# A change to a kernel

A Trainium2 kernel in raw Bass. Each change is traced through the code before it is run; then its result is given, and at the end why.

## The inputs

From the reference program:

~~~python
D_MODEL = 1024
BATCH = 1
SEQ = 256
DEPTH = 1
D_MIX = D_MODEL
D_CONV = D_MIX // 2
CONV_GROUPS = 8
D_GLA = D_MIX - D_CONV
GLA_HEADS = 4
HEAD_V = D_GLA // GLA_HEADS
HEAD_K = HEAD_V // 2
D_GLA_K = GLA_HEADS * HEAD_K
GATE_RANK = 16
GATE_NORMALIZER = 16.0
CHUNK = 64
D_FF = 2816
CONV_WIDTH = 3
EPS = 1e-6
SPLIT_SIZES = (D_CONV, D_CONV, D_CONV,
               D_GLA_K, D_GLA_K, D_GLA, D_GLA,
               GATE_RANK, GATE_RANK)
D_IN = sum(SPLIT_SIZES)
QBLK = 128
P_DIM = 256
MLA_HEADS = 8
Q_LORA = 256
KV_LORA = 128
NOPE_D = 64
ROPE_D = 32
V_D = 64
ROPE_THETA = 10000.0
ML_HEADS = 4
ML_HD = 128
ML_W = ML_HEADS * ML_HD
CONV_K = 4
MIX_W = MLA_HEADS * V_D + ML_W
IN_W = Q_LORA + KV_LORA + ROPE_D + ML_W + ML_W + ML_HEADS + ML_HEADS
N_GROUPS = 4
EXPERTS_PER_GROUP = 8
N_EXPERTS = N_GROUPS * EXPERTS_PER_GROUP
TOP_K = 2
D_EXPERT = 256
MOE_BLK = 128
_drawn_inputs = setup_inputs
def setup_inputs(seed=0):
    out = dict(first_inputs(seed))
    for name, value in second_inputs(seed + 1).items():
        if name != "x":
            out[name + "_2"] = value
    return out
def setup_inputs(seed=0):
    import zlib
    import numpy as np
    out = dict(_drawn_inputs(seed))
    spreads = {}
    factors = {'gate_bias_fwd': 2.871,
     'gate_bias_bwd': 2.804,
     'q_norm_g_2': 8.0,
     'kv_norm_g_2': 7.984,
     'conv_b_2': 3.882,
     'b_igate_2': 64.0,
     'mh_norm_g_2': 13.791,
     'ml_skip_2': 24.863,
     'b_router_group_2': 64.0,
     'b_router_expert_2': 42.057,
     'norm_ple_g_2': 64.0,
     'norm_ffn_g_2': 6.189}
    for name, (base, spread) in spreads.items():
        noise = np.random.default_rng([zlib.crc32(name.encode()), seed]).standard_normal(out[name].shape)
        drawn = base * np.exp(spread * noise) if base else spread * noise
        out[name] = jnp.asarray(drawn.astype(out[name].dtype))
    for name, factor in factors.items():
        out[name] = (out[name] * factor).astype(out[name].dtype)
    return out
~~~

## The kernel

This version passes the check below. Parts that the changes do not touch are left out, as marked.

~~~python
from contextlib import ExitStack
import numpy as np
import concourse.bass as bass
from concourse import mybir
F32 = mybir.dt.float32
F32R = mybir.dt.float32r
BF16 = mybir.dt.bfloat16
I32 = mybir.dt.int32
ALU = mybir.AluOpType
ACT = mybir.ActivationFunctionType
AX = mybir.AxisListType.X
P = 128
# ... lines 13 to 34 left out
N_EXP, N_GRP, EPG, F_EXP = 32, 4, 8, 256
COLS = 4
CAP = P // COLS
NGRP8 = N_EXP // COLS
MAXR = SEQ // CAP
UPC, DNC = 4, 2
CPG = UPC + DNC
NCHUNK = NGRP8 * CPG
# ... lines 43 to 50 left out
def build(nc, a, out):
    with ExitStack() as ctx:
# ... lines 53 to 94 left out
        def sig(name):
            name = shared[name][0] if name in shared else name
            if name not in sems:
                sems[name] = ctx.enter_context(nc.semaphore(name))
            return sems[name]
# ... lines 100 to 170 left out
        on = tmp
# ... lines 172 to 206 left out
        PTOK = off[0] - 512
# ... lines 208 to 294 left out
        TEMP = off[0]
# ... lines 296 to 321 left out
        Yl = [rounded(f"slots_low{half}", arena_at, word, 512) for half, word in enumerate((PTOK, TEMP))]
# ... lines 323 to 415 left out
        def _(sp):
# ... lines 417 to 504 left out
            sp.wait_ge(sig("rounds_ready"), 1)
            for n in range(RING, NITEM):
                g, j = divmod(n - RING, CPG)
                if j == 0:
                    ends = sp.value_load(rint[0:1, 8 + g:9 + g], min_val=1, max_val=NGRP8 * MAXR)
# ... lines 510 to 517 left out
                elif n == NCHUNK:
                    sp.dma_start(ring(n)[:, 0:UNIT // 2], w_moe[NGRP8 - 1, CPG - 1][:, 0:UNIT // 2]).then_inc(sig("last_landed"), 16)
                    sp.dma_start(ring(n)[:, UNIT // 2:UNIT], w_moe[NGRP8 - 1, CPG - 1][:, UNIT // 2:UNIT])\
# ... lines 521 to 534 left out
        def _(pool):
# ... lines 536 to 551 left out
            pool.wait_ge(sig("mask_cut"), 2)
            pool.affine_select(out=mask2[:, :, 0:CH], in_=mask2[:, :, 0:CH], compare_op=ALU.is_ge, fill=0.0,
                               base=CH - 1, pattern=[[0, 2], [0, CH]], channel_multiplier=-1).then_inc(sig("mask_cut"), 1)
            pool.affine_select(out=mask2[:, :, CH:P], in_=mask2[:, :, CH:P], compare_op=ALU.is_ge, fill=0.0,
                               base=-CH, pattern=[[0, 2], [0, CH]], channel_multiplier=1).then_inc(sig("mask_cut"), 1)
            pool.wait_ge(sig("dense_high"), 1)
            pool.tensor_tensor(piece(panel_hl(0)[1], 0, 0), piece(panel(0), 0, 0),
                               piece(panel_hl(0)[0], 0, 0).bitcast(F32), ALU.subtract).then_inc(sig("q_low"), 1)
            pool.wait_ge(sig("q_low"), 1)
            pool.wait_ge(sig("x_ready"), 2)
            n = 0
            for t, v in ((sel4.bitcast(F32), 0.0), (picked, 0.0), (ustrict, 1.0), (quarter[:, 0, :], 0.0), (quarter[:, 1, :], 0.25)):
                pool.memset(t, v).then_inc(sig("cleared2"), 1)
                n += 1
                pool.wait_ge(sig("cleared2"), n)
            for i in range(ROPE // 2):
                inv = float(np.float32(1.0) / np.float32(np.float32(THETA) ** (np.float32(2 * i) / np.float32(ROPE))))
                pool.memset(invf[:, i:i + 1], inv).then_inc(sig("cleared2"), 1)
                n += 1
                pool.wait_ge(sig("cleared2"), n)
            pool.iota(iot0, pattern=[[1, SEQ + CAP + 1]], base=0, channel_multiplier=0,
                      allow_small_or_imprecise_dtypes=True).then_inc(sig("cleared2"), 1)
            pool.wait_ge(sig("cleared2"), n + 1)
            pool.affine_select(out=picked[0:4], in_=picked[0:4], compare_op=ALU.not_equal, fill=-1.0, base=0,
                               pattern=[[-1, 4], [0, P]], channel_multiplier=1).then_inc(sig("const2"), 1)
            pool.wait_ge(sig("const2"), 1)
            pool.tensor_copy(sel4[0:4], picked[0:4]).then_inc(sig("const2"), 1)
            pool.tensor_copy(sel4[32:36], picked[0:4]).then_inc(sig("const2"), 1)
            pool.wait_ge(sig("const2"), 3)
            pool.memset(cmask, 0.0).then_inc(sig("const2"), 1)
            pool.wait_ge(sig("const2"), 4)
            pool.memset(onesr[0:4], 1.0).then_inc(sig("const2"), 1)
            pool.wait_ge(sig("const2"), 5)
            pool.affine_select(out=cmask[:, 0:P], in_=cmask[:, 0:P], compare_op=ALU.is_ge, fill=NEG, base=0,
                               pattern=[[1, P]], channel_multiplier=-1).then_inc(sig("const2"), 1)
            pool.wait_ge(sig("const2"), 6)
            pool.affine_select(out=ustrict, in_=ustrict, compare_op=ALU.is_gt, fill=0.0, base=0,
                               pattern=[[1, P]], channel_multiplier=-1).then_inc(sig("const2"), 1)
            pool.wait_ge(sig("const2"), 7)
            pool.tensor_copy(counts[:, 0:P], ustrict).then_inc(sig("const2"), 1)
            pool.wait_ge(sig("const2"), 8)
            pool.memset(counts[:, P:2 * P], 1.0).then_inc(sig("const2"), 1)
            pool.wait_ge(sig("const2"), 9)
            pool.wait_ge(sig("up_low"), (NPAIR - 1) * 4)
            pool.memset(mrow[0:1, 0:CH], 1.0).then_inc(sig("mask_built"), 1)
            pool.memset(mrow[0:1, CH:P], 0.0).then_inc(sig("mask_built"), 1)
            pool.memset(mrow[0:1, P:3 * P], NEG).then_inc(sig("mask_built"), 1)
            pool.wait_ge(sig("down_high"), 2 * (NPAIR - 1) + 1)
            pool.tensor_tensor(last_dn[1][0], DN[0][:, 0], last_dn[0][0].bitcast(F32), ALU.subtract).then_inc(sig("last_low"), 1)
            pool.wait_ge(sig("last_low"), at("last_low", 1))
            pool.wait_ge(sig("mlp_done"), 1)
            pool.memset(xmT[:, :, 0:3], 0.0).then_inc(sig("edges_ready"), 1)
            pool.wait_ge(sig("edges_ready"), 1)
            pool.memset(vext[:, :, :, 128:129], 1.0).then_inc(sig("edges_ready"), 1)
            pool.memset(v2[:, :, :, VD:VD + 1], 1.0).then_inc(sig("edges_ready"), 1)
            pool.memset(maxima.bitcast(F32), 0.0).then_inc(sig("edges_ready"), 1)
            pool.wait_ge(sig("edges_ready"), 4)
            pool.wait_ge(sig("conv2_late"), at("conv2_late", 2))
            def lower_wo(n):
                h, q = WO_PARTS[n]
                o = (slice(None), slice(2 * q, 2 * q + 2))
                pool.wait_ge(sig("dense_high"), 32 + 8 + n + 1)
                pool.tensor_tensor(wo_low[h][o], PAN[4 + h][o], wo_part(h, q).bitcast(F32), ALU.subtract).then_inc(sig("dense_rest"), 1)
                pool.wait_ge(sig("dense_rest"), 4 + n + 1)
            for n in range(4):
                lower_wo(n)
            pool.wait_ge(sig("dense_high"), 32 + 8 + 8)
            lower_wo(4)
            lower_wo(5)
            pool.wait_ge(sig("qk_done"), 4)
            pool.tensor_tensor(xcT[:], xcT[:], szT[:], ALU.mult).then_inc(sig("gates_folded"), 1)
            pool.wait_ge(sig("gates_folded"), 1)
            pool.tensor_tensor(xcT[:], xcT[:], par_c("ml_skip_2", 0, 4).unsqueeze(2).broadcast_to([P, 4, SEQ]), ALU.mult)                .then_inc(sig("gates_folded"), 1)
            pool.tensor_tensor(szT[:], szT[:], par_c("mh_norm_g_2", 0, 4).unsqueeze(2).broadcast_to([P, 4, SEQ]), ALU.mult)                .then_inc(sig("gates_folded"), 1)
            pool.wait_ge(sig("gates_folded"), 3)
            lower_wo(6)
            lower_wo(7)
            pool.wait_ge(sig("y2_late"), at("y2_late", 1))
            pool.memset(Yp.bitcast(F32), 0.0).then_inc(sig("step_clear"), 1)
            pool.wait_ge(sig("step_clear"), 1)
# ... lines 632 to 642 stand in the diff
                pool.tensor_tensor(stat[:, 22 + b:23 + b], small[:, 38 + b:39 + b], minus_half, ALU.pow).then_inc(sig("ms_ready"), 1)
        @block.scalar
        def _(act):
            def link(ins, count=[0]):
                count[0] += 1
                ins.then_inc(sig("act_chain"), 1)
                act.wait_ge(sig("act_chain"), count[0])
            act.dma_start(prow[0:NROW, :], a["rows"]).then_inc(sig("rows_landed"), 16)
            act.dma_start(frow3, a["conv_ffn"][0].rearrange("t (r c) -> r t c", c=P)).then_inc(sig("frow_landed"), 16)
            def norm(r, halves=range(TB)):
                for b in halves:
                    if r == 0:
                        act.wait_ge(sig(f"x{b}_landed"), 16)
                    else:
                        act.wait_ge(sig("x_ready"), 2 * (r - 1) + b + 1)
                    link(act.activation(junk[:], x_tok[:, b, :], ACT.Square, scale=D ** -0.5,
                                        accum_out=stat[:, 4 * r + b:4 * r + b + 1]))
                    if r == 0 and b == 0:
                        act.wait_ge(sig("cleared"), 8)
                    act.activation(stat[:, 4 * r + 2 + b:4 * r + 3 + b], stat[:, 4 * r + b:4 * r + b + 1], ACT.Sqrt,
                                   bias=epsc[:]).then_inc(sig("std_ready"), 1)
            def hand_over(r, b):
                n = 2 * r + b
                for h in range(2):
                    if h == 0:
                        act.wait_ge(sig("y_done"), n + 1)
                    else:
                        act.wait_ge(sig("yg_ready"), 2 * n + 1)
                    act.activation(junk[:, 512 * h:512 * h + 512], ps[:, 4 + 2 * b + h, :], ACT.Square, scale=D ** -0.5,
                                   accum_out=stat[:, 60 + h:61 + h]).then_inc(sig("ysq_ready"), 1)
                if n == 3:
                    act.wait_ge(sig("am_done"), at("am_done", 1))
                    act.mul(am, v3(ps[:, 3, :], M_HEADS), float(P) ** -0.5).then_inc(sig("am_ready"), 1)
                act.wait_ge(sig("yms_ready"), n + 1)
                act.wait_ge(sig("ysq_ready"), 2 * n + 2)
                act.activation(stat[:, 42 + 4 * r + b:43 + 4 * r + b], stat[:, 40 + 4 * r + b:41 + 4 * r + b], ACT.Sqrt,
                               bias=stat[:, 61:62]).then_inc(sig("ystd_ready"), 1)
                c = 4 * (r + 1) + b
                for h in range(2):
                    act.wait_ge(sig("xh_ready"), 2 * n + h + 1)
                    act.activation(junk[:, 512 * h:512 * h + 512], x_tok[:, b, 512 * h:512 * h + 512], ACT.Square, scale=D ** -0.5,
                                   accum_out=stat[:, 62 + h:63 + h]).then_inc(sig("xhsq_ready"), 1)
                act.wait_ge(sig("xms_ready"), n + 1)
                act.wait_ge(sig("xhsq_ready"), 2 * n + 2)
                act.activation(stat[:, c + 2:c + 3], stat[:, c:c + 1], ACT.Sqrt, bias=stat[:, 63:64]).then_inc(sig("std_ready"), 1)
                act.wait_ge(sig("rstd_ready"), n + 1)
                act.mul(hn[:, b, 512:D], x_tok[:, b, 512:D], stat[:, c + 2:c + 3]).then_inc(sig("hn_half"), 1)
            def round_h(j):
                b, h = divmod(j, 2)
                act.wait_ge(sig("hT_ready"), 4 + j + 1)
                o = (slice(None), slice(4 * h, 4 * h + 4), slice(b * P, b * P + P))
                act.copy(hT_hl[0][o], hT[o]).then_inc(sig("hT_high"), 1)
            act.wait_ge(sig("cleared"), 8)
            act.activation(small[:, 47:48], epsc[:], ACT.Sqrt).then_inc(sig("table_ready"), 1)
            norm(0)
            def round_panel(n, chunks=range(4)):
                act.wait_ge(sig(f"landed{n % 4}"), 16 * (n // 4 + 1))
                if n >= 2:
                    act.wait_ge(sig(PANEL_DONE[n - 2][0]), at(*PANEL_DONE[n - 2]))
                for c in chunks:
                    act.copy(piece(panel_hl(n)[0], n, c), piece(panel(n), n, c)).then_inc(sig("dense_high"), 1)
            for i in range(2):
                act.wait_ge(sig(f"q{i}_landed"), 16)
                act.copy(piece(panel_hl(0)[0], 0, i), piece(panel(0), 0, i)).then_inc(sig("dense_high"), 1)
            for j in range(4):
                b, h = divmod(j, 2)
                act.wait_ge(sig("hT_ready"), j + 1)
                o = (slice(None), slice(4 * h, 4 * h + 4), slice(b * P, b * P + P))
                act.copy(h1[0][o], hT[o]).then_inc(sig("h1_high"), 1)
            round_panel(0, (2, 3))
            act.wait_ge(sig("lr_done"), at("lr_done", 1))
            act.copy(lr[0:48], ps[0:48, 5, 0:SEQ]).then_inc(sig("lr_ready"), 1)
            round_panel(1)
            act.wait_ge(sig("q_done"), at("q_done", 1))
            act.mul(qT, ps[:, 3, :], 0.125).then_inc(sig("q_ready"), 1)
            act.wait_ge(sig("z_ready"), at("z_ready", 2))
            link(act.activation(t1, zz, ACT.Abs))
            link(act.activation(t1, t1, ACT.Exp, scale=-1.0))
            act.activation(t1, t1, ACT.Ln, bias=1.0).then_inc(sig("ln_ready"), 1)
            act.wait_ge(sig("k_done"), at("k_done", 1))
# ... lines 723 to 980 left out
            for name in ("sg_ready", "ypa_ready", "ypb_ready", "aT_ready"):
                act.sem_inc(sig(name), 1)
# ... lines 983 to 991 left out
            begun = 0
            for g in range(NGRP8):
                rounds = act.value_load(rint[0:1, g:g + 1], min_val=1, max_val=MAXR)
                with act.Fori(0, rounds) as r:
                    act_step(begun + r)
                if g == 0:
                    act.wait_ge(sig("rounds_ready"), 1)
                if g + 1 < NGRP8:
                    begun = act.value_load(rint[0:1, 8 + g:9 + g], min_val=1, max_val=NGRP8 * MAXR)
# ... lines 1001 to 1080 left out
        def _(dve):
# ... lines 1082 to 1114 left out
            def hand_over(r, gain):
                dve.wait_ge(sig("gbc_landed"), 16 * (r + 1))
                for b in range(TB):
# ... lines 1118 to 1136 left out
                    dve.sem_inc(sig("x_ready"), 1)
# ... lines 1138 to 1176 left out
            dve.sem_inc(sig("dense_low"), 1)
# ... lines 1178 to 1205 left out
            dve.sem_inc(sig("rest_ready"), 1)
# ... lines 1207 to 1231 left out
            for k in range(3):
# ... lines 1233 to 1244 left out
                dve.sem_inc(sig("S_ready"), 1)
# ... lines 1246 to 1328 left out
            dve.sem_inc(sig("tap_done"), 1)
            dve.sem_inc(sig("uact_ready"), 1)
# ... lines 1331 to 1388 left out
            dve.sem_inc(sig("ang_ready"), 1)
# ... lines 1390 to 1486 left out
            dve.sem_inc(sig("warg_all"), 1)
# ... lines 1488 to 1557 left out
            dve.sem_inc(sig("mvar_ready"), 1)
# ... lines 1559 to 1582 left out
                                      par_c(gain, 4 * h, 4).unsqueeze(2).broadcast_to([P, 4, P]),
                                      ALU.mult).then_inc(sig("hT_ready"), 1)
            def residual(b):
                dve.wait_ge(sig(("y2_done", "y2_late")[b]), at(("y2_done", "y2_late")[b], 1))
                dve.tensor_tensor(x_tok[:, b, :], x_tok[:, b, :],
                                  ps[:, 4 + 2 * b:6 + 2 * b, :].rearrange("p a b -> p (a b)"), ALU.add).then_inc(sig("x_ready"), 1)
            def residual_half(half):
                o = slice(512 * half, 512 * half + 512)
                name = ("y2_half", "y2_late")[half]
                dve.wait_ge(sig(name), at(name, 1))
                dve.tensor_tensor(x_tok[:, 1, o], x_tok[:, 1, o], ps[:, 6 + half, :], ALU.add).then_inc(sig(("x_half", "x_ready")[half]), 1)
            def rooted(b):
                dve.wait_ge(sig("std_ready"), 2 * 3 + b + 1)
                dve.reciprocal(stat[:, 14 + b:15 + b], stat[:, 14 + b:15 + b]).then_inc(sig("rffn_ready"), 1)
            io32 = iot0[:, 0:N_EXP].unsqueeze(1).broadcast_to([P, 2, N_EXP])
            em = e32[0]
            def wide(t, n):
                return t.unsqueeze(2).broadcast_to([P, 2, n])
            def across(t):
                return t.unsqueeze(1).broadcast_to([P, N_GRP, N_GRP])
            def along(t):
                return t.unsqueeze(2).broadcast_to([P, N_GRP, N_GRP])
            def compared(b):
                dve.wait_ge(sig("rffn_ready"), b + 1)
                dve.wait_ge(sig("logits_done"), at("logits_done", b + 1))
                link(dve.scalar_tensor_tensor(Lg[:, b, :], ps[:, b, 0:36], stat[:, 14 + b:15 + b], brt, ALU.mult, ALU.add))
                link(dve.tensor_tensor(gdiff[b], across(Lg[:, b, 0:N_GRP]), along(Lg[:, b, 0:N_GRP]), ALU.subtract))
            def selected(b):
                link(dve.tensor_tensor(gdiff[b], gdiff[b], ties, ALU.is_gt))
                link(dve.tensor_reduce(g4[2][:, b, :], gdiff[b], AX, ALU.max))
                link(dve.scalar_tensor_tensor(em[:, b, :].rearrange("p (g e) -> p g e", g=N_GRP),
                                              g4[2][:, b, :].unsqueeze(2).broadcast_to([P, N_GRP, EPG]), NEG,
                                              Lg[:, b, N_GRP:36].rearrange("p (g e) -> p g e", g=N_GRP), ALU.mult, ALU.add))
                dve.max(top8[:, b, :], em[:, b, :]).then_inc(sig("top_ready"), 1)
                dve.wait_ge(sig("top_ready"), b + 1)
                dve.max_index(at8[:, b, :], top8[:, b, :], em[:, b, :]).then_inc(sig("top_found"), 1)
                dve.wait_ge(sig("top_found"), b + 1)
                dve.tensor_tensor(chosen2[:, :, b, :], io32, wide(at8[:, b, 0:2], N_EXP), ALU.is_equal).then_inc(sig("sel_ready"), 1)
            residual(0)
            residual_half(0)
            turned(3, "norm_ffn_g_2", (0, 1))
            for name in ("hot_ready", "ohw_ready", "xga_ready", "xgb_ready", "a_ready", "sc_ready"):
                dve.sem_inc(sig(name), 1)
            rooted(0)
            link(dve.tensor_tensor(ties, across(iot[:, 0:N_GRP]), along(iot[:, 0:N_GRP]), ALU.is_lt))
            link(dve.tensor_scalar(ties, ties, -2.0 ** -126, None, ALU.mult))
            link(dve.tensor_copy(marks, iot[:, 0:SEQ].rearrange("p (m t) -> p m t", t=CAP)[:, :, 0]))
            link(dve.tensor_scalar(marks[:, 0:1], ones[:, 0:1], -1.0, None, ALU.mult))
            residual_half(1)
            turned(3, "norm_ffn_g_2", (2,))
            compared(0)
            selected(0)
            rooted(1)
            compared(1)
            selected(1)
            gl_ = Lg[:, :, 0:N_GRP]
            dve.wait_ge(sig("sel_ready"), at("sel_ready", 2))
            link(dve.tensor_tensor(chosen, chosen2[:, 0], chosen2[:, 1], ALU.add))
            dve.tensor_tensor(sm[4].unsqueeze(2), top8[:, :, 1:2], top8[:, :, 0:1], ALU.subtract).then_inc(sig("msub_ready"), 1)
            link(dve.tensor_reduce(sm[0], gl_, AX, ALU.max))
            dve.wait_ge(sig("rank_done"), at("rank_done", 1))
            link(dve.tensor_reduce(rcnt, ps[:, 3, 64:96].rearrange("p (g c) -> p g c", c=COLS), AX, ALU.max))
            link(dve.tensor_tensor(v3(rgt, 8), rcnt.unsqueeze(2).broadcast_to([P, NGRP8, MAXR]),
                                   marks.unsqueeze(1).broadcast_to([P, NGRP8, MAXR]), ALU.is_ge))
            with nc.allow_low_precision(reason="counts up to eight"):
                dve.tensor_reduce(rint[:, 0:8], v3(rgt, 8), AX, ALU.add).then_inc(sig("first_count"), 1)
            link(dve.scalar_tensor_tensor(RK, v3(ps[:, 3, 0:64], 2), 1.0, chosen, ALU.add, ALU.mult))
            hot4, ohw4 = (t.rearrange("p b (c s) -> p b c s", c=COLS) for t in (hot, OHW))
            def choose(made, done, g, first_slot):
                e0 = COLS * g
                rank = RK[:, :, e0:e0 + COLS].unsqueeze(3).broadcast_to([P, 2, COLS, CAP])
                slots = first_slot.unsqueeze(1).unsqueeze(1).broadcast_to([P, 2, COLS, CAP])
                dve.wait_ge(sig("hot_ready"), made + 1)
                dve.wait_ge(sig("ohw_ready"), done + 1)
                dve.wait_ge(sig("gxb_done"), done + 1)
                dve.tensor_tensor(hot4, slots, rank, ALU.is_equal).then_inc(sig("hot_ready"), 1)
            def lower_slots(half, n):
                bank, name = ((3, "ypa_ready"), (2, "ypb_ready"))[half]
                dve.wait_ge(sig(name), n + 1)
                dve.tensor_tensor(Yl[half], ps[:, bank, :], Yp[:, half, :].bitcast(F32), ALU.subtract).then_inc(sig("yl_ready"), 1)
# ... lines 1663 to 1671 stand in the diff
                        dve.wait_ge(sig("hot_ready"), n + g + 2)
                        dve.wait_ge(sig("oht_done"), n + 1)
                        dve.tensor_tensor(ohw4, hot4, wt, ALU.mult).then_inc(sig("ohw_ready"), 1)
                    dve.wait_ge(sig(f"gx{name}_done"), n + 2)
                    dve.tensor_tensor(xg[:, 4 * h:4 * h + 4, :], v3(ps[:, h, :], 4),
                                      par_c("norm_ffn_g_2", 4 * h, 4).unsqueeze(2).broadcast_to([P, 4, P]),
                                      ALU.mult).then_inc(sig(f"xg{name}_ready"), 1)
                if g < NGRP8 - 1:
                    lower_slots(0, n)
                choose(n + g + 1, n + 1, g, iot[:, bass.ds(r * CAP + CAP, CAP)])
                dve.wait_ge(sig("oht_done"), n + 2)
                dve.tensor_reduce(gslot, ps[:, 0, 0:256], AX, ALU.add).then_inc(sig("gslot_ready"), 1)
                dve.wait_ge(sig("gslot_ready"), n + 1)
                dve.wait_ge(sig("sg_ready"), n + 2)
# ... lines 1686 to 1693 stand in the diff
            rounds_of = {0: dve.value_load(rint[0:1, 0:1], min_val=1, max_val=MAXR)}
            dve.wait_ge(sig("rt_exp"), 2)
            link(dve.tensor_reduce(sm[5], g4[1], AX, ALU.add))
            link(dve.scalar_tensor_tensor(sm[5], sm[4], 1.0, sm[5], ALU.add, ALU.mult))
            link(dve.reciprocal(sm[6], sm[5]))
            link(dve.tensor_tensor(sm[7], sm[6], sm[4], ALU.mult))
            link(dve.tensor_tensor(e32[1], chosen2[:, 0], wide(sm[6], N_EXP), ALU.mult))
            link(dve.tensor_tensor(e32[2], chosen2[:, 1], wide(sm[7], N_EXP), ALU.mult))
            link(dve.tensor_tensor(WK, e32[1], e32[2], ALU.add))
            link(dve.tensor_reduce(rtab[:, 0:8], v3(rgt, 8), AX, ALU.add))
            link(dve.tensor_tensor_scan(rtab[:, 8:16], ones[:, 0:8], rtab[:, 0:8], 0.0, ALU.mult, ALU.add))
# ... lines 1705 to 1714 stand in the diff
                        dve.tensor_copy(pw[:, b, 512 * half:512 * half + 512], ps[:, q % 2, :]).then_inc(sig("pw_ready"), 1)
                if g > 0:
                    choose(begun + g, begun, g, iot[:, 0:CAP])
                    rounds_of[g] = dve.value_load(rint[0:1, g:g + 1], min_val=1, max_val=MAXR)
                rounds = rounds_of[g]
                with dve.Fori(0, rounds) as r:
                    dve_step(begun + r, g, r)
                begun = dve.value_load(rint[0:1, 8 + g:9 + g], min_val=1, max_val=NGRP8 * MAXR)
            def lower_hp(j):
                b, h = divmod(j, 2)
                o = (slice(None), slice(4 * h, 4 * h + 4), slice(b * P, b * P + P))
                dve.wait_ge(sig("y1_high"), 7 + HP_ORDER.index(j) + 1)
                dve.tensor_tensor(hpT[1][o], hT[o], hpT[0][o].bitcast(F32), ALU.subtract).then_inc(sig("y1_low"), 1)
            def lower_gate(n):
                h, q = divmod(n, 4)
                o = (slice(None), slice(2 * q, 2 * q + 2))
                dve.wait_ge(sig("dense_high"), 48 + GATE_PIECES.index(n) + 1)
                dve.tensor_tensor(wpg_low[h][o], wpg[h][o], wpg_high[h][o].bitcast(F32), ALU.subtract).then_inc(sig("dense_rest"), 1)
            def turned_ple(j):
                b, h = divmod(j, 2)
                dve.wait_ge(sig("hT_done"), 4 * 4 + TURN_ORDER.index(j) + 1)
                dve.tensor_tensor(hT[:, 4 * h:4 * h + 4, b * P:(b + 1) * P], v3(ps[:, TURN_BANK[j], :], 4),
                                  par_c("norm_ple_g_2", 4 * h, 4).unsqueeze(2).broadcast_to([P, 4, P]),
                                  ALU.mult).then_inc(sig("hT_ready"), 1)
            dve.wait_ge(sig("half_back"), at("half_back", rounds))
            for b in range(TB):
                dve.tensor_copy(x_tok[:, b, 512:D], ps[:, 5 + 2 * b, :]).then_inc(sig("x_ready"), 1)
            turned_ple(1)
            lower_slots(0, begun)
            turned_ple(3)
            dve.wait_ge(sig("moe_done"), 1)
            dve.tensor_copy(x_tok[:, 0, 0:512], ps[:, 4, :]).then_inc(sig("x_ready"), 1)
            lower_gate(2)
            lower_hp(3)
            lower_gate(3)
            lower_gate(0)
            lower_hp(0)
            lower_gate(1)
            lower_hp(2)
            lower_hp(1)
            for n in range(4, 8):
                lower_gate(n)
            dve.wait_ge(sig("pw_ready"), at("pw_ready", 4))
            dve.wait_ge(sig("xs_ready"), 3)
            dve.wait_ge(sig("x_ready"), 9)
            dve.wait_ge(sig("gbc_landed"), 48)
            def finished(n):
                b, lo, hi, _ = OUT_PARTS[n]
                o = (slice(None), b, slice(lo, hi))
                dve.wait_ge(sig("sgate_ready"), n + 1)
                link(dve.tensor_tensor(sgate[o], sgate[o], pw[o], ALU.mult))
                dve.tensor_tensor(x_tok[o], x_tok[o], sgate[o], ALU.add).then_inc(sig("xo_ready"), 1)
            def weighted(n):
                b, lo, hi, _ = OUT_PARTS[n]
                o = (slice(None), b, slice(lo, hi))
                dve.wait_ge(sig("xo_ready"), n + 1)
                dve.tensor_tensor(hn[o], x_tok[o], gbc[:, lo:hi], ALU.mult).then_inc(sig("weight_ready"), 1)
            for n in range(3):
                finished(n)
                weighted(n)
            dve.wait_ge(sig("xsq_ready"), 3)
            dve.scalar_tensor_tensor(small[:, 38:39], small[:, 34:35], EPS, small[:, 35:36], ALU.add, ALU.add).then_inc(sig("sum_ready"), 1)
            finished(3)
            finished(4)
            weighted(3)
            dve.wait_ge(sig("xsq_ready"), 4)
            link(dve.scalar_tensor_tensor(small[:, 45:46], small[:, 36:37], EPS, small[:, 37:38], ALU.add, ALU.add))
            dve.wait_ge(sig("xsq_ready"), 5)
            dve.tensor_tensor(small[:, 39:40], small[:, 44:45], small[:, 45:46], ALU.add).then_inc(sig("sum_ready"), 1)
            weighted(4)
            dve.wait_ge(sig("ms_ready"), 2)
            dve.wait_ge(sig("weight_ready"), 2)
            dve.tensor_scalar(hn[:, 1, 0:512], hn[:, 1, 0:512], stat[:, 23:24], None, ALU.mult).then_inc(sig("out_ready"), 1)
        @block.tensor
        def _(pe):
            def keep_busy(bank, n):
                for _ in range(n):
                    pe.matmul(ps[:, bank, :], zb[:, 0:P], zb[:], start=True, stop=True, skip_group_check=True)
            pe.wait_ge(sig("cleared"), 5)
            keep_busy(4, 6)
# ... lines 1795 to 1983 left out
            for h in range(2):
                last = up_tokens(1, 2 * h, 2 * h + 2)
                last.then_inc(sig("u_done"), 1)
                pe.sem_inc(sig("up_used"), 2)
# ... lines 1988 to 2014 left out
            pe.sem_inc(sig("down_used"), 1)
# ... lines 2016 to 2057 left out
            pe.sem_inc(sig("mlp_done"), 2)
# ... lines 2059 to 2073 left out
            def compressed_done():
                pe.wait_ge(sig("c_done"), at("c_done", 1))
                pe.sem_inc(sig("a2_used"), 1)
# ... lines 2077 to 2123 left out
            pe.sem_inc(sig("zw_used"), 1)
# ... lines 2125 to 2158 left out
            pe.sem_inc(sig("uq_used"), 1)
# ... lines 2160 to 2281 left out
                        pe.wait_ge(sig("x_half"), at("x_half", 1))
                    else:
                        pe.wait_ge(sig("x_ready"), 2 * (r - 1) + b + 1)
                    if r == 4 and h == 1:
                        pe.wait_ge(sig("xs_ready"), 2 + b + 1)
                    for k in range(4):
                        last = pe.transpose(ps[:, j, k * P:(k + 1) * P], x_tok[:, b, (4 * h + k) * P:(4 * h + k + 1) * P], ident[:])
                    last.then_inc(sig("hT_done"), 1)
            def logits(b):
                for k in range(KD):
                    if k % 4 == 0:
                        if b == 0 or k == 0:
                            pe.wait_ge(sig("hT_ready"), 4 * 3 + 2 * b + k // 4 + 1)
                    if b == 1 and k >= 4:
                        pe.wait_ge(sig("h_last"), k - 3)
                    if k == 0 and b == 0:
                        pe.wait_ge(sig("hT_ready"), 4 * 3 + 2)
                    last = pe.matmul(ps[:, b, 0:36], hT[:, k, b * P:(b + 1) * P], wr[:, k, :], start=(k == 0), stop=(k == KD - 1))
                last.then_inc(sig("logits_done"), 1)
            pe.wait_ge(sig("y1_low"), 6)
            for half in range(2):
                last = out_product(0, half, range(4, KD))
            last.then_inc(sig("y2_done"), 1)
            pe.wait_ge(sig("y1_low"), 7)
            out_product(1, 0, range(4, KD)).then_inc(sig("y2_half"), 1)
            pe.wait_ge(sig("pT_ready"), at("pT_ready", 1))
            turn_x(3, 0)
            out_product(1, 1, range(4, KD)).then_inc(sig("y2_late"), 1)
            turn_x(3, 1, (0,))
            logits(0)
            turn_x(3, 1, (1,))
            logits(1)
            tri, every = counts[:, 0:P], counts[:, P:2 * P]
            def set_sum(half):
                pe.wait_ge(sig("x_ready"), 6)
                return pe.matmul(ps[:, 6 + half, :], ident[:], x_tok[:, 1, 512 * half:512 * half + 512], start=True, stop=False,
                                 skip_group_check=True)
            for name, n in (("gxa_done", 1), ("gxb_done", 1), ("oht_done", 1), ("at_done", 1), ("upw_used", UPC), ("downw_used", DNC)):
                pe.sem_inc(sig(name), n)
            set_sum(0)
            set_sum(1).then_inc(sig("acc_set"), 1)
            pe.wait_ge(sig("sel_ready"), at("sel_ready", 2))
            first, second = ([chosen2[:, i, b, :] for i in range(2)] for b in range(TB))
            for o, terms in ((slice(0, 32), [(tri, t) for t in first]),
                             (slice(32, 64), [(every, t) for t in first] + [(tri, t) for t in second]),
                             (slice(64, 96), [(every, t) for t in first + second])):
                for n, (w, t) in enumerate(terms):
                    last = pe.matmul(ps[:, 3, o], w, t, start=(n == 0), stop=(n == len(terms) - 1))
            last.then_inc(sig("rank_done"), 1)
            keep_busy(1, 4)
            pe.wait_ge(sig("step_clear"), 2)
            pe.wait_ge(sig("first_count"), at("first_count", 1))
            def landed_chunk(n):
                pe.wait_ge(sig(f"ring{n % RING}_landed"), landings(n))
            def gather(n, g):
                pe.wait_ge(sig("xs_ready"), 2)
                pe.wait_ge(sig("sc_ready"), n + 1)
                pe.wait_ge(sig("hot_ready"), n + g + 2)
                for h, name in ((0, "a"), (1, "b")):
                    pe.wait_ge(sig(f"xg{name}_ready"), n + 1)
                    for k in range(4 * h, 4 * h + 4):
                        for b in range(TB):
                            last = pe.matmul(ps[:, h, (k % 4) * P:(k % 4 + 1) * P], x_tok[:, b, k * P:(k + 1) * P], hot[:, b, :],
                                             start=(b == 0), stop=(b == 1))
                    last.then_inc(sig(f"gx{name}_done"), 1)
            def expert_up(n, g):
                pe.wait_ge(sig("yl_ready"), 2 * n + 1)
                for j in range(UPC):
                    if j == 2:
                        turn(n)
                    landed_chunk(item(CPG * g + j))
                    if j % 2 == 0:
                        pe.wait_ge(sig("xga_ready" if j == 0 else "xgb_ready"), n + 2)
                    for kk in range(2):
                        k = 2 * j + kk
                        for c in range(COLS):
                            last = pe.matmul(ps[CAP * c:CAP * c + CAP, 2, :], xg[:, k, CAP * c:CAP * c + CAP],
                                             up_chunk(CPG * g + j)[:, c, kk, :], start=(k == 0), stop=(k == KD - 1))
                    last.then_inc(sig("upw_used"), 1)
            def slots_back(b, half, low):
# ... lines 2362 to 2367 stand in the diff
                pe.wait_ge(sig("ypa_ready"), n + 1)
                slots_back(b, 0, False)
                pe.wait_ge(sig("yl_ready"), n * 2 + 2)
                if g < NGRP8 - 1:
                    slots_back(b, 1, True)
                slots_back(b, 0, True).then_inc(sig("scatter_done"), 1)
            def scatter_half(n):
                pe.wait_ge(sig("sc_ready"), n + 1)
                pe.wait_ge(sig("ypb_ready"), n + 1)
                for b in range(TB):
                    slots_back(b, 1, False)
                pe.wait_ge(sig("yl_ready"), n * 2 + 1)
                slots_back(0, 1, True)
                return slots_back(1, 1, True)
            def turn(n):
                pe.wait_ge(sig("ohw_ready"), n + 2)
                for b in range(TB):
                    last = pe.transpose(ps[:, 0, b * P:(b + 1) * P], OHW[:, b, :], ident[:])
                last.then_inc(sig("oht_done"), 1)
            def turn_act(n):
                pe.wait_ge(sig("a_ready"), n + 2)
                for f in range(2):
                    last = pe.transpose(ps[:, 3, f * P:(f + 1) * P], sg[:, f * P:(f + 1) * P], ident[:])
                last.then_inc(sig("at_done"), 1)
            def down_half(n, g, j, fs=range(2)):
                half, bank = ((1, 2), (0, 3))[j]
                m = CPG * g + UPC + j
                for f in fs:
                    if m == NCHUNK - 1 and f == 0:
                        pe.wait_ge(sig("last_landed"), at("last_landed", 16))
                    else:
                        landed_chunk(item(m))
                    for c in range(COLS):
                        last = pe.matmul(ps[CAP * c:CAP * c + CAP, bank, :], aT[:, f, CAP * c:CAP * c + CAP],
                                         down_chunk(m)[:, f, c, :], start=(f == 0), stop=(f == 1))
                return last
            def expert_down(n, g):
                pe.wait_ge(sig("aT_ready"), n + 2)
                down_half(n, g, 0).then_inc(sig("downw_used"), 1)
                if g < NGRP8 - 1:
                    down_half(n, g, 1).then_inc(sig("downw_used"), 1)
                    return
                pe.wait_ge(sig("sc_ready"), n + 2)
                keep_sharp(6)
                down_half(n, g, 1, (0,))
                scatter_half(n + 1).then_inc(sig("half_back"), 1)
                keep_sharp(4)
                down_half(n, g, 1, (1,)).then_inc(sig("downw_used"), 1)
            def keep_sharp(n):
                for _ in range(n):
                    pe.matmul(ps[:, 1, 0:256], SC[:, 0:P], SC, start=True, stop=True, skip_group_check=True)
            def pe_step(n, g):
                gather(n, g)
                expert_up(n, g)
                scatter(n, g, 0)
                turn_act(n)
                scatter(n, g, 1)
                expert_down(n, g)
            def ple_product(done):
                pe.wait_ge(sig("pT_ready"), at("pT_ready", 1))
                landed_chunk(PLE_AT)
                pe.wait_ge(sig("sc_ready"), done + 1)
                pe.wait_ge(sig("xgb_ready"), done + 1)
                for q in range(4):
                    b, half = divmod(q, 2)
                    if q >= 2:
                        pe.wait_ge(sig("pw_ready"), at("pw_ready", q - 1))
                    for k in range(2):
                        last = pe.matmul(ps[:, q % 2, :], pT[:, k, b * P:(b + 1) * P], wple[:, k, 512 * half:512 * half + 512],
                                         start=(k == 0), stop=(k == 1))
                    last.then_inc(sig("pw_done"), 1)
                pe.wait_ge(sig("pw_ready"), at("pw_ready", 4))
            begun = 0
            for g in range(NGRP8):
                if g == NGRP8 - 1:
                    ple_product(begun)
                    scatter_half(begun)
                rounds = pe.value_load(rint[0:1, g:g + 1])
                with pe.Fori(0, rounds) as r:
                    pe_step(begun + r, g)
                if g == 0:
                    pe.wait_ge(sig("rounds_ready"), 1)
                begun = pe.value_load(rint[0:1, 8 + g:9 + g], min_val=1, max_val=NGRP8 * MAXR)
# ... lines 2451 to 2475 left out
            pe.wait_ge(sig("ypa_ready"), begun + 1)
# ... lines 2477 to 2480 left out
            pe.wait_ge(sig("yl_ready"), begun * 2 + 2)
# ... lines 2482 to 2499 left out
def kernel(**inputs):
# ... lines 2501 to 2509 left out
    up = up.reshape(NGRP8, COLS, UPC, 2, P, 2 * F_EXP).transpose(0, 2, 4, 1, 3, 5).reshape(NGRP8, UPC, P, UNIT)
    down = _np.asarray(inputs["w_down_e_2"])[0].reshape(NGRP8, COLS, 2, P, DNC, 512).transpose(0, 4, 3, 2, 1, 5)[:, ::-1]
    down = down.reshape(NGRP8, DNC, P, UNIT)
# ... lines 2513 to 2537 left out
~~~

## The check

Each version is built for the chip and then run in the instruction-level simulator with its race detector on. The run must end, and the outputs must be finite and agree with the reference within bounds. A version can fail by a data race, a semaphore race, a deadlock, NaN or inf, wrong values, a read of memory that it has not written, or a refusal by the build. The simulator fills memory that was never written with NaN and refuses most reads of bytes that still belong to an earlier tile.

## Change 1, to the kernel above

~~~diff
--- before.py
+++ after.py
@@ -632,11 +632,13 @@
             pool.memset(SC.bitcast(F32), 0.0).then_inc(sig("step_clear"), 1)
             pool.wait_ge(sig("step_clear"), 2)
             pool.memset(minus_half, -0.5).then_inc(sig("step_clear"), 1)
-            pool.wait_ge(sig("step_clear"), 3)
+            pool.wait_ge(sig("rounds_ready"), 1)
+            pool.memset(Yl[1].bitcast(F32), 0.0).then_inc(sig("step_clear"), 1)
+            pool.wait_ge(sig("step_clear"), 4)
             for b in range(TB):
                 pool.wait_ge(sig("std_ready"), 2 * 4 + b + 1)
                 pool.tensor_scalar(stat[:, 16 + b:17 + b], stat[:, 16 + b:17 + b], EPS, None, ALU.add).then_inc(sig("step_clear"), 1)
-                pool.wait_ge(sig("step_clear"), 4 + b)
+                pool.wait_ge(sig("step_clear"), 5 + b)
                 pool.tensor_tensor(stat[:, 18 + b:19 + b], stat[:, 16 + b:17 + b], minus_half, ALU.pow).then_inc(sig("rple_ready"), 1)
             for b in range(TB):
                 pool.wait_ge(sig("sum_ready"), b + 1)
@@ -1663,9 +1665,7 @@
             def dve_step(n, g, r):
                 e0 = COLS * g
                 wt = WK[:, :, e0:e0 + COLS].unsqueeze(3).broadcast_to([P, 2, COLS, CAP])
-                if g < NGRP8 - 1:
-                    lower_slots(1, n)
-                else:
+                if g == NGRP8 - 1:
                     lower_slots(0, n)
                 for h, name in ((0, "a"), (1, "b")):
                     if h == 1:
@@ -1686,8 +1686,7 @@
                 dve.scalar_tensor_tensor(sg, sg, gslot, ps[:, 2, F_EXP:2 * F_EXP], ALU.mult, ALU.mult).then_inc(sig("a_ready"), 1)
                 dve.wait_ge(sig("scatter_done"), n * 2 + 2)
                 dve.tensor_scalar(SC, ps[:, 0, 0:256], 0.0, None, ALU.is_gt).then_inc(sig("sc_ready"), 1)
-                if g == NGRP8 - 1:
-                    lower_slots(1, n + 1)
+                lower_slots(1, n + 1)
             choose(0, 0, 0, iot[:, 0:CAP])
             dve.tensor_tensor(g4[1], gl_, wide(sm[0], N_GRP), ALU.subtract).then_inc(sig("gsub_ready"), 1)
             dve.wait_ge(sig("first_count"), at("first_count", 1))
@@ -1705,10 +1704,10 @@
             dve.tensor_copy(rint[:, 8:16], rtab[:, 8:16]).then_inc(sig("rounds_ready"), 1)
             dve.wait_ge(sig("rounds_ready"), 1)
             dve.wait_ge(sig("step_clear"), 2)
+            dve.sem_inc(sig("yl_ready"), 1)
             begun = 0
             for g in range(NGRP8):
                 if g == NGRP8 - 1:
-                    lower_slots(1, begun)
                     for q in range(4):
                         b, half = divmod(q, 2)
                         dve.wait_ge(sig("pw_done"), at("pw_done", q + 1))
@@ -2362,6 +2361,8 @@
                 return pe.matmul(ps[:, 4 + 2 * b + half, :], SC[:, b * P:(b + 1) * P], Yl[half] if low else Yp[:, half, :],
                                  start=False, stop=True, skip_group_check=True)
             def scatter(n, g, b):
+                if g == 0 and b == 0:
+                    pe.wait_ge(sig("step_clear"), 4)
                 if g < NGRP8 - 1:
                     pe.wait_ge(sig("ypb_ready"), n + 1)
                     slots_back(b, 1, False)
~~~

### Trace

1. The diff, hunk by hunk.
 - Pool: between the `minus_half` memset and the `stat` work, a wait on `rounds_ready` and a memset of `Yl[1].bitcast(F32)` are added. `step_clear` grows by one, and the later waits become 4 and `5 + b`.
 - `dve_step`, start: `lower_slots(1, n)` is gone for g < 7; `lower_slots(0, n)` stays for g = 7. Touches PSUM bank 2, `Yp`, `Yl[1]`, `yl_ready`, `ypb_ready`.
 - `dve_step`, end: `lower_slots(1, n + 1)` now runs for every g.
 - DVE before the groups: `dve.sem_inc(sig("yl_ready"), 1)` is added, and the `lower_slots(1, begun)` in front of the `pw` copies at g = 7 is removed.
 - PE `scatter`: at g = 0, b = 0 a wait `step_clear` >= 4 is added.

2. Do the `yl_ready` values still match? In the old code, step n gave 2n+1 from half 1 and 2n+2 from half 0. In the new code the bare increment gives 1. Step 0 runs `lower_slots(0, 0)` to 2, then `lower_slots(1, 1)` to 3. Step 1 gives 4 and 5. A middle step n = 5 gives 12 and 13.
 At g = 7 with `begun` = N, the last step of group 6 has already left 2N+1, which the removed call used to supply. Step N then gives 2N+2 and 2N+3. After the loop, `lower_slots(0, begun)` gives 2·begun+2.
 PE asks 2n+1 in `expert_up`, 2n+2 in `scatter`, 2n+1 in `scatter_half(begun)`, 2n+3 in `scatter_half(n + 1)`, and `begun * 2 + 2` at the end. Each value has the same meaning as before, except that value 1 now stands for no write.

3. Value 1 and the first trip. Who writes `Yl[1]` before `slots_back(b, 1, True)` at n = 0? Only the Pool memset. PE waits for `step_clear` >= 4 in `scatter(0, 0, 0)`, before any `slots_back`. The Pool increments are `Yp` 1, `SC` 2, `minus_half` 3, `Yl[1]` 4; the next increment comes after `pool.wait_ge(sig("step_clear"), 4)`. So 4 requires all four. `scatter(0, 0, 1)` follows on the same queue. Later trips of group 0 repeat a wait already met. The product is zero `SC` times zero `Yl[1]`, so nothing is added, as intended.

4. Pool counts. `minus_half` and `Yl[1]` may be in flight together, with no wait on 3 between them. They touch different bytes, and nothing printed waits for exactly 3. The Trainium skill's GPSIMD page says consecutive Pool instructions are no barrier between cores, but the wait on 4 covers both before `minus_half` is read by `ALU.pow`. The `tensor_scalar` of b = 0 makes 5 and that of b = 1 makes 6; the waits are `5 + b`. The waits on 2 by DVE and PE can only be met by the first two, since Pool waits for 2 before issuing the third. This closes.

5. Is the Pool memset early relative to other tenants of `Yl[1]`? It sits at `TEMP`, a name that suggests routing temporaries; the allocation lines are left out. The old first write was the DVE's `lower_slots(1, 0)`, after the routing code in DVE order and after `ypb_ready` >= 1. The new write follows `rounds_ready`, the increment on `dve.tensor_copy(rint[:, 8:16], ...)`, the last routing instruction. The reductions before it are linked, and ACT's part is behind `dve.wait_ge(sig("rt_exp"), 2)`. PE's reads of `chosen2` are behind `rank_done`.
 Between that copy and the old write the DVE issued only waits and `rint` loads, since `choose(0, 0, 0, ...)` comes earlier. What stays live into the steps (`RK`, `WK`, `hot`) already had to survive the old write of `Yl[1]`. No printed access falls in the gap.

6. Is the operand legal? Memset on Pool to SBUF is allowed, and the bitcast form is the one used for `Yp.bitcast(F32)`, likewise a matmul operand of the same kind. Zero needs no rounding. PSUM is not touched by the Pool line.

7. The bare increment removes the old read of bank 2 and its `ypb_ready` >= 1 wait before `expert_up(0)` writes bank 2. Could an old reader of bank 2 be overtaken? DVE readers all precede the completed `rounds_ready` copy, because `dve.wait_ge(sig("rounds_ready"), 1)` stands before the increment; so the sequencer's early firing does no harm. ACT readers precede `rt_exp`, if that is issued after the `act.sem_inc` lines; those ACT lines are left out. PE's own path to `expert_up(0)` also waits on `xga_ready` 2 and `ohw_ready` 2, which come after these. No printed reader escapes.

8. The moved call at the end of step n, `lower_slots(1, n + 1)`: it waits `ypb_ready` >= n+2 and then reads bank 2 and `Yp[:, 1, :]`. Before it stands `dve.wait_ge(sig("scatter_done"), n * 2 + 2)`, so both scatters of step n have finished reading `Yl[1]`; the overwrite is safe. At n = 0 that wait also orders it after the Pool memset, through PE.
 Next writer of bank 2: `expert_up(n + 1)`, which waits `yl_ready` 2n+3. `down_half(n, g, 1)` writes bank 3 meanwhile, and `gather(n + 1)` banks 0 and 1, so no bank is shared with the DVE read. ACT's copy out of bank 2 is finished when it raises `ypb_ready`, the same condition the old read used.

9. Can the new wait inside step n hang? `ypb_ready` n+2 needs ACT's copy after `down_half(n, g, 0)`. PE gets there after `scatter(n, g, 1)`, which needs `yl_ready` 2n+2 (given earlier in step n), and `aT_ready` n+2, which comes from `a_ready` n+2, also earlier in step n. Nothing on that printed path needs a later DVE line such as the next group's `choose`. `act_step(begun + r)` takes no group number, and the old group 7 already made the DVE wait for `ypb_ready` n+2 at the end of the step with that same ACT code. PE in groups 0 to 6 is simpler there: no `scatter_half(n + 1)`. Weight chunks come from SP, whose printed waits include `rounds_ready`, already raised.

10. Other cycles: Pool waits for `rounds_ready` after giving `step_clear` 2, which is all DVE and PE need to go on. `rounds_ready` needs `first_count`, `rt_exp` and `rank_done`, none of them from Pool after that point. PE's wait for 4 then closes through Pool. The delayed `rple_ready` work needs `std_ready` 9, which belongs to the norm after the expert groups, so it loses nothing.

11. Transition to g = 7: `ple_product` writes banks 0 and 1 only, after `sc_ready` done+1. `scatter_half(begun)` reads `Yl[1]` at `yl_ready` 2·begun+1, now given at the end of group 6. `ypb_ready` begun+1 is the same copy. The first step of group 7 overwrites `Yl[1]` only at its end, after `scatter_done` of both scatters; those scatters stand behind `scatter_half(begun)` on PE, whose matmuls complete in order by the skill's tensor-engine page.

12. Weighing: counts, buffers and banks agree for first, middle and last trips. The riskiest new access is the Pool memset of `Yl[1]` at `TEMP`, closed before by `pool.wait_ge(sig("rounds_ready"), 1)` and after by `pe.wait_ge(sig("step_clear"), 4)`. What remains open is an unprinted tenant of `TEMP` or an unprinted use of `step_clear`. The forecast is a pass.

Verdict before the run: it passes the check (chance of passing: 83 in 100).

### Result

The version passed the check.

## Why change 1 passed

A near version failed with a semaphore race:

~~~text
SemaphoreRace: DVE (I-2703) increments semaphore 172:yl_ready from 1 to 2 and is not ordered after PE (I-5956)'s wait for it >= 1, which can be met by Pool (I-640) (incremented it to 1) and also by this update: on hardware the wait may pass after either.
~~~

From that version to this one:

~~~diff
--- before.py
+++ after.py
@@ -634,10 +634,10 @@
             pool.memset(minus_half, -0.5).then_inc(sig("step_clear"), 1)
             pool.wait_ge(sig("rounds_ready"), 1)
-            pool.memset(Yl[1].bitcast(F32), 0.0).then_inc(sig("yl_ready"), 1)
-            pool.wait_ge(sig("step_clear"), 3)
+            pool.memset(Yl[1].bitcast(F32), 0.0).then_inc(sig("step_clear"), 1)
+            pool.wait_ge(sig("step_clear"), 4)
             for b in range(TB):
                 pool.wait_ge(sig("std_ready"), 2 * 4 + b + 1)
                 pool.tensor_scalar(stat[:, 16 + b:17 + b], stat[:, 16 + b:17 + b], EPS, None, ALU.add).then_inc(sig("step_clear"), 1)
-                pool.wait_ge(sig("step_clear"), 4 + b)
+                pool.wait_ge(sig("step_clear"), 5 + b)
                 pool.tensor_tensor(stat[:, 18 + b:19 + b], stat[:, 16 + b:17 + b], minus_half, ALU.pow).then_inc(sig("rple_ready"), 1)
             for b in range(TB):
@@ -1705,4 +1705,5 @@
             dve.wait_ge(sig("rounds_ready"), 1)
             dve.wait_ge(sig("step_clear"), 2)
+            dve.sem_inc(sig("yl_ready"), 1)
             begun = 0
             for g in range(NGRP8):
@@ -2361,4 +2362,6 @@
                                  start=False, stop=True, skip_group_check=True)
             def scatter(n, g, b):
+                if g == 0 and b == 0:
+                    pe.wait_ge(sig("step_clear"), 4)
                 if g < NGRP8 - 1:
                     pe.wait_ge(sig("ypb_ready"), n + 1)
~~~

The weakest place is the start value of `yl_ready`. PE waits for it >= 1 in `expert_up(0, 0)`, and DVE's `lower_slots(0, 0)` raises it next. That DVE line follows PE's `gather`, through `gxb_done`, but nothing printed puts it after PE's wait in `expert_up`. The near version let Pool's memset make the first increment, so Pool and DVE could each meet the wait. Its message says so: DVE (I-2703) raises `yl_ready` from 1 to 2, unordered after PE (I-5956)'s wait for it >= 1, which Pool (I-640) can also meet.

Here `dve.sem_inc(sig("yl_ready"), 1)` makes the 1, so every printed increment is DVE's, and 1 precedes 2 on that one queue. The rule behind the message: an increment that a wait does not count, but that could meet it in place of a counted one, must be ordered after that wait or after the increments that the wait counts.

Pool's write is now counted on `step_clear` instead. A count of 4 includes the memset, every printed `step_clear` increment is Pool's, and Pool goes on to 5 only after waiting for 4. `pe.wait_ge(sig("step_clear"), 4)` stands before the first `slots_back`, so the zero fill of `Yl[1]` is complete before it is read. Later counts still meet PE's waits: 2n+1 stands before DVE's step n, which then gives 2n+2 and 2n+3. Chip behaviour: not run.

The trace in hindsight. The forecast was right, but the printed race was never asked about: step 2 checked values, not which engines can meet a wait. Step 3 decided the data side, by `step_clear` 4.

Step 7 is false in "path to `expert_up(0)` also waits on `xga_ready` 2 and `ohw_ready` 2": the `ohw_ready` 2 wait is inside `expert_up`, in `turn(n)` at j == 2, after the first bank 2 matmuls; `xga_ready` 2 does stand before them.

Step 5 is false in "only waits and `rint` loads": group 0's load, `rounds_of = {0: dve.value_load(...)}`, precedes the `rounds_ready` copy.

Steps 5, 7, 8 and 9 leaned on left-out allocation or ACT lines; the pass settles those doubts for the simulator only.

To carry over. When a bare increment or another engine's write replaces the first increment of a counted semaphore, check that each increment that could meet an early wait in place of a counted one is ordered after that wait or after the increments it counts, and that the reader's waits still cover the other engine's write, as `step_clear` >= 4 does here.
